# A change to a kernel

A Trainium2 kernel in raw Bass. Each change is traced through the code before it is run; then its result is given, and at the end why.

## The inputs

From the reference program:

~~~python
D_MODEL = 1024
BATCH = 1
SEQ = 512
DEPTH = 1
CHUNK = 64
PLE_DIM = 256
SG_BLOCK = 128
SG_GROUPS = 4
SG_WIDTH = 512
SG_GROUP_CH = SG_WIDTH // SG_GROUPS
SB_HEADS = 8
SB_HEAD_DIM = 64
SB_WIDTH = SB_HEADS * SB_HEAD_DIM
SB_QBLOCK = 128
IN_SIZES = (SG_WIDTH, SG_WIDTH, SB_WIDTH, SB_WIDTH, SB_WIDTH, D_MODEL, D_MODEL)
IN_PROJ_WIDTH = 2 * SG_WIDTH + 3 * SB_WIDTH + 2 * D_MODEL
IN_SPLITS = (SG_WIDTH, 2 * SG_WIDTH, 2 * SG_WIDTH + SB_WIDTH, 2 * SG_WIDTH + 2 * SB_WIDTH,
             2 * SG_WIDTH + 3 * SB_WIDTH, 2 * SG_WIDTH + 3 * SB_WIDTH + D_MODEL)
N_EXPERTS = 64
N_GROUPS = 8
TOPK_GROUPS = 4
TOP_K = 8
EXPERT_FF = 256
SHARED_FF = 256
ROUTED_SCALE = 2.5
MOE_BLOCK = 128
LN_EPS = 1e-5
DEEPNORM_ALPHA = (2.0 * DEPTH) ** 0.25
DEEPNORM_BETA = (8.0 * DEPTH) ** -0.25
kernel_name = "hybrid_sgmlp_stickbreak_moe_deepnorm"
_drawn_inputs = setup_inputs
def setup_inputs(seed: int = 0) -> dict:
    key = jax.random.key(seed)
    ks = jax.random.split(key, 26)
    L = DEPTH
    D = D_MODEL
    def nrm(k, shape, scale):
        return jax.random.normal(k, shape, jnp.float32) * scale
    return {
        "x": nrm(ks[0], (BATCH, SEQ, D), 1.0),
        "p": nrm(ks[1], (DEPTH, BATCH, SEQ, PLE_DIM), 1.0),
        "ln_in_g": 1.0 + nrm(ks[2], (D,), 0.02),
        "ln_in_b": nrm(ks[3], (D,), 0.02),
        "w_in": nrm(ks[4], (L, D, IN_PROJ_WIDTH), D ** -0.5),
        "sg_ln_g": 1.0 + nrm(ks[5], (L, SG_WIDTH), 0.02),
        "sg_ln_b": nrm(ks[6], (L, SG_WIDTH), 0.02),
        "sg_w_s": nrm(ks[7], (L, SG_GROUPS, SG_BLOCK, SG_BLOCK), SG_BLOCK ** -0.5),
        "sg_b_s": 1.0 + nrm(ks[8], (L, SG_GROUPS, SG_BLOCK), 0.1),
        "w_branch_a": nrm(ks[9], (L, SG_WIDTH, D), SG_WIDTH ** -0.5),
        "w_branch_b": nrm(ks[10], (L, SB_WIDTH, D), SB_WIDTH ** -0.5),
        "w_out": nrm(ks[11], (L, D, D), D ** -0.5 * DEEPNORM_BETA),
        "ln1_g": 1.0 + nrm(ks[12], (L, D), 0.02),
        "ln1_b": nrm(ks[13], (L, D), 0.02),
        "router_w": nrm(ks[14], (L, D, N_EXPERTS), D ** -0.5),
        "router_bias": nrm(ks[15], (L, N_EXPERTS), 0.01),
        "moe_w_gate": nrm(ks[16], (L, N_EXPERTS, D, EXPERT_FF), D ** -0.5),
        "moe_w_up": nrm(ks[17], (L, N_EXPERTS, D, EXPERT_FF), D ** -0.5),
        "moe_w_down": nrm(ks[18], (L, N_EXPERTS, EXPERT_FF, D), EXPERT_FF ** -0.5 * DEEPNORM_BETA),
        "sh_w_gate": nrm(ks[19], (L, D, SHARED_FF), D ** -0.5),
        "sh_w_up": nrm(ks[20], (L, D, SHARED_FF), D ** -0.5),
        "sh_w_down": nrm(ks[21], (L, SHARED_FF, D), SHARED_FF ** -0.5 * DEEPNORM_BETA),
        "ple_w_proj": nrm(ks[22], (L, PLE_DIM, D), PLE_DIM ** -0.5 * DEEPNORM_BETA),
        "ple_w_gate": nrm(ks[23], (L, D, D), D ** -0.5),
        "ln2_g": 1.0 + nrm(ks[24], (L, D), 0.02),
        "ln2_b": nrm(ks[25], (L, D), 0.02),
    }
def setup_inputs(seed=0):
    import zlib
    import numpy as np
    out = dict(_drawn_inputs(seed))
    spreads = {}
    factors = {'sg_ln_g': 3.49, 'sg_ln_b': 3.434, 'ln2_g': 2.854, 'ln2_b': 2.807}
    for name, (base, spread) in spreads.items():
        noise = np.random.default_rng([zlib.crc32(name.encode()), seed]).standard_normal(out[name].shape)
        drawn = base * np.exp(spread * noise) if base else spread * noise
        out[name] = __import__('jax').numpy.asarray(drawn.astype(out[name].dtype))
    for name, factor in factors.items():
        out[name] = (out[name] * factor).astype(out[name].dtype)
    return out
~~~

## The kernel

This version passes the check below. Parts that the changes do not touch are left out, as marked.

~~~python
from contextlib import ExitStack
from dataclasses import dataclass
import concourse.bass as bass
from concourse import mybir
P = 128
D = 1024
SEQ = 512
NT = SEQ // P
KD = D // P
SG = 512
SGG = 4
HEADS = 8
HD = 64
NE = 64
NGRP = 8
FF = 256
PLE = 256
# ... lines 18 to 22 left out
HC = 2048
# ... lines 24 to 43 left out
class Memory:
    def __init__(self, nc, base, cap):
        def at(name, shape, dtype, kib):
            return nc.alloc_sbuf_tensor_at(name, shape, dtype, offset=base + int(kib * KB))
        self.raw = at("raw", [P, NRAW, HC], F32, 0)
        self.w_hi = at("w_hi", [P, NSPLIT, HC], F32R, 16)
        self.w_lo = at("w_lo", [P, NSPLIT, HC], F32R, 48)
        self.act_hi = at("act_hi", [P, KD, SEQ], F32R, 80)
        self.act_lo = at("act_lo", [P, KD, SEQ], F32R, 96)
# ... lines 53 to 61 left out
        self.ln_g = at("ln_g", [P, D], F32, 168)
        self.ln_b = at("ln_b", [P, D], F32, 172)
# ... lines 64 to 85 left out
        self.peak = at("peak", [P, 1], F32, 205.875)
# ... lines 87 to 112 left out
        self.gu_raw = at("gu_raw", [P, 4, HC], F32, 112)
        self.dn_raw = at("dn_raw", [P, 2, HC], F32, 184)
        self.dn_hi = at("dn_hi", [P, 2, HC], F32R, 0)
        self.dn_lo = at("dn_lo", [P, 2, HC], F32R, 152)
# ... lines 117 to 121 left out
        self.hT_hi = at("hT_hi", [P, 2, 2 * cap], F32R, 100)
# ... lines 123 to 135 stand in the diff
    nc.gpsimd.memset(m.future_bf[:], 0.0).then_inc(base_set, 1)
# ... lines 137 to 151 left out
    rounds = -(-SEQ // cap)
# ... lines 153 to 162 left out
class NormSemaphores:
    def __init__(self, nc, ctx):
# ... lines 165 to 171 stand in the diff
        self.norms = 0
        self.links = 0
class RowNorm:
# ... lines 175 to 185 stand in the diff
    def stored(self, sp):
        sp.wait_ge(self.s.rows_out, 16 * (self.before + NT))
# ... lines 188 to 200 left out
    def deviate(self, act, t):
        act.wait_ge(self.s.moments, self.before + t + 1)
        deviation(self.nc, self.m, t).then_inc(self.s.rooted, 1)
    def finish(self, dve, t):
        dve.wait_ge(self.s.rooted, self.before + t + 1)
        scale_and_shift(self.nc, self.m, lambda ins: self.chained(dve, ins), t).then_inc(self.s.stats_done, 1)
    def centre(self, act, t):
        m = self.m
        act.wait_ge(self.s.stats_done, self.before + t + 1)
        self.nc.scalar.activation(m.x[:, t], m.x[:, t], ACT.Identity, bias=m.nmr[:, t],
                                  scale=m.rstd[:, t]).then_inc(self.s.scaled, 1)
# ... lines 212 to 230 stand in the diff
        dve.wait_ge(s.rooted, count)
        nc.vector.reciprocal(m.rstd[:, t], m.rstd[:, t]).then_inc(s.stats_done, 1)
        dve.wait_ge(s.scaled, count)
# ... lines 234 to 239 stand in the diff
    def view(self, t):
        b = self.banks[t % len(self.banks)]
        return self.ps[:, b:b + 2].rearrange("p b (k n) -> p (b k) n", n=P)
    def turn(self, pe, t):
        b = self.banks[t % len(self.banks)]
        pe.wait_ge(self.s.normed, self.before + t + 1)
        if t >= len(self.banks):
            pe.wait_ge(self.s.lo_done, self.before + t + 1 - len(self.banks))
        for k in range(KD):
            last = self.nc.tensor.transpose(self.ps[:, b + k // 4, (k % 4) * P:(k % 4 + 1) * P],
                                            self.m.x[:, t, k::KD], self.m.ident[:])
        last.then_inc(self.s.turned, 1)
    def high_part(self, act, t):
        act.wait_ge(self.s.turned, self.before + t + 1)
        self.nc.scalar.activation(self.m.act_hi[:, :, t * P:(t + 1) * P], self.view(t),
                                  ACT.Copy).then_inc(self.s.hi_done, 1)
    def low_part(self, dve, t):
        m = self.m
        dve.wait_ge(self.s.hi_done, self.before + t + 1)
        self.nc.vector.tensor_tensor(m.act_lo[:, :, t * P:(t + 1) * P], self.view(t),
                                     m.act_hi[:, :, t * P:(t + 1) * P].bitcast(F32),
                                     ALU.subtract).then_inc(self.s.lo_done, 1)
def dense_pieces(a):
    def columns(w, k, c, half):
        rows = k // 2
# ... lines 265 to 271 left out
        rows = "(p k) n -> p k n" if c < 2 else "(k p) n -> p k n"
        pieces.append(w.rearrange(rows, p=P)[:, :, (c % 2) * 512:(c % 2 + 1) * 512])
# ... lines 274 to 280 left out
class WeightRing:
# ... lines 282 to 284 left out
        self.loaded = [ctx.enter_context(nc.semaphore(f"{tag}_loaded{i}")) for i in range(self.slots)]
        self.hi_split = ctx.enter_context(nc.semaphore(f"{tag}_hi_split"))
        self.lo_split = ctx.enter_context(nc.semaphore(f"{tag}_lo_split"))
        self.freed = {}
    def load(self, sp, i):
        if i >= self.slots:
            sp.wait_ge(self.lo_split, i - self.slots + 1)
        dst = self.raw[i % self.slots].rearrange("p (k n) -> p k n", n=512)
        src = self.pieces[i]
        if not isinstance(src, tuple):
            sp.dma_start(dst, src).then_inc(self.loaded[i % self.slots], 16)
        else:
            sp.dma_start(dst[:, :, 0:FF], src[0]).then_inc(self.loaded[i % self.slots], 16)
            sp.dma_start(dst[:, :, FF:512], src[1]).then_inc(self.loaded[i % self.slots], 16)
    def loads_of(self, i):
        return 16 * sum(1 + isinstance(self.pieces[j], tuple) for j in range(i % self.slots, i + 1, self.slots))
    def split_hi(self, act, i):
        act.wait_ge(self.loaded[i % self.slots], self.loads_of(i))
        if i >= NSPLIT:
            act.wait_ge(*self.freed[i - NSPLIT])
        self.nc.scalar.activation(self.m.w_hi[:, i % NSPLIT], self.raw[i % self.slots],
                                  ACT.Copy).then_inc(self.hi_split, 1)
    def split_lo(self, eng, i, unit=None):
        eng.wait_ge(self.hi_split, i + 1)
        (unit or self.nc.vector).tensor_tensor(self.m.w_lo[:, i % NSPLIT], self.raw[i % self.slots],
                                     self.m.w_hi[:, i % NSPLIT].bitcast(F32),
                                     ALU.subtract).then_inc(self.lo_split, 1)
    def ready(self, pe, i):
        pe.wait_ge(self.lo_split, i + 1)
    def hi(self, i):
        return self.m.w_hi[:, i % NSPLIT].rearrange("p (k n) -> p k n", n=512)
    def lo(self, i):
        return self.m.w_lo[:, i % NSPLIT].rearrange("p (k n) -> p k n", n=512)
def product3(nc, out, x_hi, x_lo, w_hi, w_lo, first, last):
    nc.tensor.matmul(out, x_hi, w_hi, start=first, stop=False)
    nc.tensor.matmul(out, x_hi, w_lo, start=False, stop=False)
    return nc.tensor.matmul(out, x_lo, w_hi, start=False, stop=last)
class Expert:
    def __init__(self, r, quad, q):
        quad, q = quad + q // 4, q % 4
        self.r, self.quad, self.q = r, quad, q
        self.e = 4 * quad + q
        self.b = q % 2
        self.it = r * NE + self.e
        self.turn4 = r * (NE // 4) + quad + 1
        self.turn2 = r * (NE // 2) + 2 * quad + q // 2 + 1
    def next(self, n):
        return Expert(self.r, self.quad, self.q + n)
class FirstExperts:
    def __init__(self, nc, m, ctx, a, acc_odd_dram):
        def sem(name):
            return ctx.enter_context(nc.semaphore(f"moe_{name}"))
# ... lines 337 to 341 left out
    def load_half(self, sp, x, half):
        rows = self.weights[half][bass.ds(x.e, 1)].rearrange("o (p k) n -> p o (k n)", p=P)
# ... lines 344 to 353 left out
class MergedTurn:
    BANKS = (3, 5)
    def __init__(self, nc, m, ps, ctx):
        self.nc, self.m, self.ps = nc, m, ps
        self.turned, self.hi_done, self.lo_done, self.rows_in = (
            ctx.enter_context(nc.semaphore(f"merged_{n}")) for n in ("turned", "hi_done", "lo_done", "rows_in"))
# ... lines 360 to 362 left out
    def turn(self, pe, t):
        if t >= 2:
            pe.wait_ge(self.lo_done, t - 1)
        b = self.BANKS[t % 2]
        for k in range(KD):
            last = self.nc.tensor.transpose(self.ps[:, b + k // 4, (k % 4) * P:(k % 4 + 1) * P],
                                            self.m.merged[:, t, k::KD], self.m.ident[:])
        last.then_inc(self.turned, 1)
    def high_part(self, act, t):
        act.wait_ge(self.turned, t + 1)
        self.nc.scalar.activation(self.m.act_hi[:, :, t * P:(t + 1) * P], self.view(t), ACT.Copy).then_inc(self.hi_done, 1)
    def low_part(self, dve, t):
        dve.wait_ge(self.hi_done, t + 1)
        self.nc.vector.tensor_tensor(self.m.act_lo[:, :, t * P:(t + 1) * P], self.view(t),
                                     self.m.act_hi[:, :, t * P:(t + 1) * P].bitcast(F32),
                                     ALU.subtract).then_inc(self.lo_done, 1)
def mix_stage(nc, m, ps, stack, norm_semaphores, a, h0, ring, merged_turn, CAP):
    MAIN, SIDE, Z, TURN, YB = (0, 1), 2, (3, 4), (5, 6), 7
# ... lines 381 to 383 left out
    def sem(name):
        return stack.enter_context(nc.semaphore(f"mix_{name}"))
    half_used, projected, gelu_out, copied = sem("half_used"), sem("projected"), sem("gelu_out"), sem("copied")
# ... lines 387 to 397 left out
    norm = RowNorm(nc, m, ps, norm_semaphores, banks=(3, 5))
# ... lines 399 to 410 left out
        qb, last = divmod(p - 3, 4)
        return qb if p >= 3 and last == 3 else None
    def unit_bank(u):
        return FIRST_UNITS[u] if u < len(FIRST_UNITS) else MAIN[u % 2]
    def sync(sp):
        def load_rows(t):
# ... lines 417 to 424 stand in the diff
        sp.dma_start(m.sg_w[:], a["sg_w_s"][0].rearrange("g i j -> i g j")).then_inc(small_in, 16)
# ... lines 426 to 442 left out
    def gpsimd(pool):
        set_constants(nc, m, pool, base_set, constants_set, CAP)
    def tensor(pe):
# ... lines 446 to 454 left out
        def rows_unit(u, c, t, between=None):
            unit_start(u)
            for half in range(2):
# ... lines 458 to 467 left out
# ... lines 468 to 473 stand in the diff
# ... lines 474 to 483 left out
# ... lines 484 to 491 stand in the diff
# ... lines 492 to 578 left out
        def turn(s):
            pe.wait_ge(a_ready, s + 1)
            if s >= 2:
                pe.wait_ge(aT_ready, s - 1)
            for c in range(width(s) // P):
                last = nc.tensor.transpose(ps[:, TURN[s % 2], c * P:(c + 1) * P],
                                           m.sig_pos[s % 4][:, c * P:(c + 1) * P], m.ident[:])
            last.then_inc(a_turned, 1)
# ... lines 587 to 619 left out
    def scalar(act):
# ... lines 621 to 636 stand in the diff
            act.wait_ge(projected, u + 1)
# ... lines 638 to 707 left out
    def vector(dve):
# ... lines 709 to 713 left out
# ... lines 714 to 725 stand in the diff
        norm.low_part(dve, 2)
        norm.finish_on_vector(dve, 3)
# ... lines 728 to 834 left out
    MAIN = (7, 2)
    FIRST = DENSE_PIECES - 4
    def sem(name):
        return stack.enter_context(nc.semaphore(f"out_{name}"))
# ... lines 839 to 841 left out
    norm = RowNorm(nc, m, ps, norm_semaphores, banks=(0,))
    routing.rows_stored = (norm_semaphores.rows_out, 16 * (norm.before + NT))
    routing.row_norm, routing.products_done = norm, (summed, 2 * NT)
    def sync(sp):
        routing.load_router(sp)
        sp.wait_ge(*ring.freed[FIRST - 1])
        norm.load_affine(sp, a["ln1_g"][0], a["ln1_b"][0])
        early.load_gate_up(sp, Expert(0, 0, 0))
        ring.load(sp, FIRST + 4)
        ring.load(sp, FIRST + 5)
        sp.wait_ge(merged_turn.lo_done, NT)
        early.load_gate_up(sp, Expert(0, 0, 1))
        for t in range(NT):
            if t == NT - 1:
                sp.wait_ge(ring.lo_split, FIRST + 6)
                routing.load_down(sp)
            norm.store(sp, t, h1)
# ... lines 859 to 926 left out
    def gpsimd(pool):
        for t in range(NT - 1):
            norm.shift(pool, t)
            if t == 1:
                early.clear(pool, 0)
                early.store_zeros(pool)
                early.clear(pool, 1)
                routing.set_tags(pool)
    return Stage(sync, tensor, scalar, vector, gpsimd)
class Routing:
    LOGIT, SCORE, MAIN, POS = 0, 3, (5, 6, 1, 2), 7
# ... lines 938 to 942 left out
        def sem(name):
            return ctx.enter_context(nc.semaphore(f"route_{name}"))
        self.nc, self.m, self.ps, self.a, self.ring = nc, m, ps, a, ring
# ... lines 946 to 954 left out
        self.chain, self.index_base, self.rows_out = sem("chain"), sem("index_base"), sem("rows_out")
        self.links = 0
# ... lines 957 to 960 left out
    def load_down(self, sp):
        sp.dma_start(self.m.sh_down[:], self.a["sh_w_down"][0].rearrange("(p j) n -> p (j n)", p=P)) \
          .then_inc(self.down_in, 16)
# ... lines 964 to 972 left out
        nc, m, ps = self.nc, self.m, self.ps
# ... lines 974 to 979 left out
        nc, m, ps = self.nc, self.m, self.ps
# ... lines 981 to 986 left out
        nc, m, ps, ring = self.nc, self.m, self.ps, self.ring
# ... lines 988 to 997 left out
        nc, m, ps = self.nc, self.m, self.ps
# ... lines 999 to 1008 left out
        nc, m, ps = self.nc, self.m, self.ps
# ... lines 1010 to 1018 left out
        nc, m, ps = self.nc, self.m, self.ps
# ... lines 1020 to 1124 left out
        nc, m, ps = self.nc, self.m, self.ps
# ... lines 1126 to 1136 left out
    def add_rows(self, dve, t):
        m, b = self.m, self.SUM[t]
        dve.wait_ge(self.summed, t + 1)
        rows = m.x[:, t].rearrange("p (c n) -> p c n", n=512)
        self.nc.vector.scalar_tensor_tensor(out=rows, in0=rows, scalar=ALPHA, in1=self.ps[:, b:b + 2],
                                            op0=ALU.mult, op1=ALU.add).then_inc(self.acc_ready, 1)
def experts_stage(nc, m, ps, stack, a, h1, acc_dram, acc_odd_dram, CAP, early, routing, embedding):
    GU, HT, XT, Y, TAGS = (0, 1), 2, 3, 5, 7
    ROW_COLS, WEIGHT_COLS = 384, 416
    LEAD = 2
# ... lines 1147 to 1151 left out
    def sem(name):
# ... lines 1153 to 1158 stand in the diff
                                                       sem("get_ready"), sem("put_ready"))
# ... lines 1160 to 1162 left out
    h_turned, hT_hi, hT_lo, y_sum, y_ready = (sem("h_turned"), sem("hT_hi"), sem("hT_lo"), sem("y_sum"),
                                              sem("y_ready"))
    passed = sem("passed")
# ... lines 1166 to 1179 stand in the diff
        with eng.Fori(1, QUADS - 2) as quad:
            for q in range(4):
                step(Expert(r, quad, q))
# ... lines 1183 to 1188 stand in the diff
        def load_gate_up(x):
# ... lines 1190 to 1202 stand in the diff
                if at not in (0, -1, -2):
                    load_gate_up(x.next(2))
                if first and at == 0:
# ... lines 1206 to 1221 stand in the diff
        pe.sem_inc(x_turned, LEAD4)
    def tensor(pe):
        def locate(x):
            pe.wait_ge(hot_ready, x.it + 1)
            pe.wait_ge(found, x.it + LEAD)
# ... lines 1227 to 1330 left out
            locate_part(Expert(0, 0, q), WEIGHT_COLS + 8 * q, 3, located)
# ... lines 1332 to 1339 stand in the diff
            if half == 0:
# ... lines 1341 to 1350 stand in the diff
                                 ACT.Copy).then_inc(x_hi, 1)
        def silu(x):
            act.wait_ge(gu_sum, x.it + 1 + LEAD)
# ... lines 1354 to 1363 left out
        def put_list(x, at=99):
# ... lines 1365 to 1377 left out
        def body(r, first):
            if not first:
                for q in range(2):
                    split(Expert(r, 0, q), 0)
                    split(Expert(r, 0, q), 1)
# ... lines 1383 to 1394 stand in the diff
                    put_list(x)
                    scale_y(x, bank=XT)
                    return
                if at != 0:
                    split(x.next(1), 0)
                if at not in (0, 1, 2):
# ... lines 1401 to 1409 stand in the diff
                silu(x)
                split_x(x.next(1))
                if at not in (0, -3, -2):
# ... lines 1413 to 1419 stand in the diff
        act.wait_ge(*routing.products_done)
# ... lines 1421 to 1433 left out
        routing.copy_hT(act, 3)
# ... lines 1435 to 1442 stand in the diff
            nc.vector.tensor_tensor(m.onehot[:, x.b],
                                    m.slots[:, bass.ds(x.r * CAP, CAP)].unsqueeze(1).to_broadcast([P, NT, CAP]),
# ... lines 1445 to 1463 left out
        def list_rows(x):
            dve.wait_ge(found, x.it + 1 + LEAD)
            dve.wait_ge(x_turned, x.it - 4 + 1 + LEAD4)
            nc.vector.tensor_scalar(m.get_idx[x.q][0:CAP],
                                    m.found[0:CAP, bass.ds(x.e, 1), 0:1].rearrange("p o c -> p (o c)"),
                                    FAR, None, ALU.add).then_inc(get_ready, 1)
        def split(x, half):
# ... lines 1471 to 1479 stand in the diff
# ... lines 1480 to 1482 left out
        def times_up(x):
            dve.wait_ge(silu_out, x.it + 1)
# ... lines 1485 to 1490 left out
        def body(r, first):
            if not first:
# ... lines 1493 to 1500 left out
# ... lines 1501 to 1510 stand in the diff
                    split(x.next(1), 0)
                if at not in (0, -3, -2):
# ... lines 1513 to 1520 stand in the diff
                times_up(x)
                if first and at == 0:
                    routing.add_rows(dve, 2)
                if at != 0:
# ... lines 1525 to 1531 stand in the diff
            all_experts(dve, r, step)
        dve.sem_inc(found, LEAD)
        dve.sem_inc(x_lo, LEAD)
        dve.sem_inc(h_ready, LEAD)
        dve.sem_inc(gu_lo, 2 * LEAD)
# ... lines 1537 to 1561 left out
        routing.add_rows(dve, 1)
# ... lines 1563 to 1570 stand in the diff
            pool.wait_ge(get_ready, x.it + 1)
            pool.wait_ge(x_turned, x.it - 4 + 1 + LEAD4)
# ... lines 1573 to 1587 left out
        def body(r, first):
# ... lines 1589 to 1602 left out
            for b in range(2):
                pool.wait_ge(put[b], 16 * ((r + 1) * (NE // 2) + ZEROS[b]))
# ... lines 1605 to 1607 left out
# ... lines 1608 to 1615 stand in the diff
    def __init__(self, nc, m, ps, ctx, norm_semaphores, a, acc_dram, acc_odd_dram, out):
        def sem(name):
            return ctx.enter_context(nc.semaphore(f"ple_{name}"))
        self.nc, self.m, self.ps, self.a, self.norm_semaphores = nc, m, ps, a, norm_semaphores
        self.acc, self.out = (acc_dram, acc_odd_dram), out
        w = a["ple_w_gate"][0].rearrange("(p k) n -> p k n", p=P)
        self.ring = WeightRing(nc, m, ctx, "ple", [w[:, 4 * half:4 * half + 4, c * 512:(c + 1) * 512]
                                                   for c in range(2) for half in range(2)], m.ple_raw)
        self.p_in, self.pw_in, self.scattered = sem("p_in"), sem("pw_in"), sem("scattered")
        self.rows_in = [sem(f"rows_in{t}") for t in range(NT)]
        self.p_turned, self.pT_ready, self.p_sum, self.p_out = sem("p_turned"), sem("pT_ready"), sem("p_sum"), sem("p_out")
        self.row_sum, self.turned, self.hi_done, self.lo_done = (sem("row_sum"), sem("turned"), sem("hi_done"),
                                                                 sem("lo_done"))
        self.summed, self.gate_ready, self.gate_used, self.added = (sem("summed"), sem("gate_ready"),
# ... lines 1630 to 1665 stand in the diff
        nc, m, ps, ring, MAIN = self.nc, self.m, self.ps, self.ring, self.MAIN
        def turn(t):
            pe.wait_ge(self.row_sum, t + 1)
            if t >= 2:
                pe.wait_ge(self.lo_done, t - 1)
            b = self.TURN[t % 2]
            for k in range(KD):
                last = nc.tensor.transpose(ps[:, b + k // 4, (k % 4) * P:(k % 4 + 1) * P], m.x[:, t, k::KD], m.ident[:])
            last.then_inc(self.turned, 1)
# ... lines 1675 to 1682 left out
        for u in range(2 * NT):
# ... lines 1684 to 1686 left out
            if u >= 2:
                pe.wait_ge(self.p_out, u - 1)
            for j in range(2):
                last = nc.tensor.matmul(ps[:, MAIN[c]], m.pT[:, j, t * P:(t + 1) * P],
                                        m.p_w[:, j * D + c * 512:j * D + (c + 1) * 512],
                                        start=(j == 0), stop=(j == 1))
# ... lines 1693 to 1699 stand in the diff
                pe.wait_ge(self.p_out, 2 * NT - 1 + u)
            else:
                pe.wait_ge(self.gate_ready, u - 1)
            if c == 0:
                pe.wait_ge(self.lo_done, t + 1)
            for kk in range(KD):
                i = 2 * c + kk // 4
                if t == 0 and kk % 4 == 0:
                    ring.ready(pe, i)
                last = product3(nc, ps[:, MAIN[c]], m.act_hi[:, kk, t * P:(t + 1) * P],
# ... lines 1710 to 1719 stand in the diff
                                 ACT.Copy).then_inc(self.hi_done, 1)
        for t in range(NT):
            act.wait_ge(self.p_turned, t + 1)
            nc.scalar.activation(m.pT[:, :, t * P:(t + 1) * P],
# ... lines 1724 to 1733 stand in the diff
                act.wait_ge(self.summed, u + 1)
                if u >= 2:
# ... lines 1736 to 1768 stand in the diff
                dve.wait_ge(self.gate_used, u + 1)
                nc.vector.tensor_tensor(m.x[:, t, cols], m.x[:, t, cols], m.gate_out[:, c],
# ... lines 1771 to 1778 stand in the diff
                self.norm.finish(dve, t)
                self.norm.gain(dve, t)
def encoder_block(nc, a, out, CAP=SLOTS):
    h0 = nc.dram_tensor("h0_rows", [SEQ, D], F32, kind="Internal").ap()
    h1 = nc.dram_tensor("h1_rows", [SEQ, D], F32, kind="Internal").ap()
    acc_dram = nc.dram_tensor("residual_rows", [SEQ, D], F32, kind="Internal").ap()
    acc_odd_dram = nc.dram_tensor("odd_rows", [SEQ, D], F32, kind="Internal").ap()
    m = Memory(nc, (nc.sbuf_base + 31) // 32 * 32, CAP)
    with ExitStack() as ctx:
        ps = ctx.enter_context(nc.psum_tensor("ps", [P, 8, 512], F32))
        norm = NormSemaphores(nc, ctx)
        ring = WeightRing(nc, m, ctx, "dense", dense_pieces(a), [m.raw[:, i] for i in range(NRAW)])
# ... lines 1791 to 1793 left out
        embedding = Embedding(nc, m, ps, ctx, norm, a, acc_dram, acc_odd_dram, out[0])
# ... lines 1795 to 1799 left out
        def _(sp):
# ... lines 1801 to 1842 left out
~~~

## The check

Each version is built for the chip and then run in the instruction-level simulator with its race detector on. The run must end, and the outputs must be finite and agree with the reference within bounds. A version can fail by a data race, a semaphore race, a deadlock, NaN or inf, wrong values, a read of memory that it has not written, or a refusal by the build. The simulator fills memory that was never written with NaN and refuses most reads of bytes that still belong to an earlier tile.

## Change 1, to the kernel above

~~~diff
--- before.py
+++ after.py
@@ -123,13 +123,13 @@
         self.hT_lo = at("hT_lo", [P, 2, 2 * cap], F32R, 110)
         self.y = [at(f"y{i}", [P, D], F32, 102 + 4 * i) for i in range(2)]
         self.onehot = at("onehot", [P, 2, NT, cap], BF16, 181)
-        self.p = at("p_rows", [P, NT, PLE], F32, 112)
-        self.pT = at("pT", [P, 2, SEQ], F32, 116)
-        self.p_w = at("p_w", [P, HC], F32, 120)
-        self.gate_out = at("gate_out", [P, 2, 512], F32, 112)
+        self.p = at("p_rows", [P, NT, PLE], F32, 184)
+        self.pT = at("pT", [P, 2, SEQ], F32, 188)
+        self.p_w = at("p_w", [P, HC], F32, 192)
+        self.gate_out = at("gate_out", [P, 2, 512], F32, 184)
         self.pp = at("pp", [P, NT, D], F32, 0)
         self.x_odd = [at(f"x_odd{i}", [P, 2, D], F32, kib) for i, kib in enumerate((144, 176))]
-        self.ple_raw = [at(f"ple_raw{i}", [P, HC], F32, kib)[:] for i, kib in enumerate((128, 136, 184, 192))]
+        self.ple_raw = [at(f"ple_raw{i}", [P, HC], F32, kib)[:] for i, kib in enumerate((128, 136, 112, 120))]
 def set_constants(nc, m, pool, base_set, constants_set, cap):
     nc.gpsimd.memset(m.ident[:], 0.0).then_inc(base_set, 1)
     nc.gpsimd.memset(m.ident_bf[:], 0.0).then_inc(base_set, 1)
@@ -165,7 +165,7 @@
         def sem(name):
             return ctx.enter_context(nc.semaphore(f"norm_{name}"))
         self.rows_in = [sem(f"rows_in{t}") for t in range(NT)]
-        self.affine_in, self.rows_out = sem("affine_in"), sem("rows_out")
+        self.gain_in, self.shift_in, self.rows_out = sem("gain_in"), sem("shift_in"), sem("rows_out")
         self.moments, self.rooted, self.stats_done = sem("moments"), sem("rooted"), sem("stats_done")
         self.scaled, self.gained, self.normed, self.turned = sem("scaled"), sem("gained"), sem("normed"), sem("turned")
         self.hi_done, self.lo_done, self.chain = sem("hi_done"), sem("lo_done"), sem("chain")
@@ -175,11 +175,11 @@
     def __init__(self, nc, m, ps, s, banks=(0,)):
         self.nc, self.m, self.ps, self.s, self.banks = nc, m, ps, s, banks
         self.before = s.norms * NT
-        self.affine_count = 32 * (s.norms + 1)
+        self.affine_count = 16 * (s.norms + 1)
         s.norms += 1
     def load_affine(self, sp, gain, bias):
-        sp.dma_start(self.m.ln_g[:], gain.partition_broadcast(P)).then_inc(self.s.affine_in, 16)
-        sp.dma_start(self.m.ln_b[:], bias.partition_broadcast(P)).then_inc(self.s.affine_in, 16)
+        sp.dma_start(self.m.ln_g[:], gain.partition_broadcast(P)).then_inc(self.s.gain_in, 16)
+        sp.dma_start(self.m.ln_b[:], bias.partition_broadcast(P)).then_inc(self.s.shift_in, 16)
     def store(self, sp, t, rows):
         sp.wait_ge(self.s.normed, self.before + t + 1)
         sp.dma_start(rows[t * P:(t + 1) * P, :], self.m.x[:, t]).then_inc(self.s.rows_out, 16)
@@ -212,19 +212,19 @@
     def gain(self, dve, t):
         m = self.m
         if t == 0:
-            dve.wait_ge(self.s.affine_in, self.affine_count)
+            dve.wait_ge(self.s.gain_in, self.affine_count)
         dve.wait_ge(self.s.scaled, self.before + t + 1)
         self.nc.vector.tensor_tensor(m.x[:, t], m.x[:, t], m.ln_g[:], ALU.mult).then_inc(self.s.gained, 1)
     def shift(self, pool, t):
         m = self.m
         if t == 0:
-            pool.wait_ge(self.s.affine_in, self.affine_count)
+            pool.wait_ge(self.s.shift_in, self.affine_count)
         pool.wait_ge(self.s.gained, self.before + t + 1)
         self.nc.gpsimd.tensor_tensor(m.x[:, t], m.x[:, t], m.ln_b[:], ALU.add).then_inc(self.s.normed, 1)
     def finish_on_vector(self, dve, t):
         nc, m, s, count = self.nc, self.m, self.s, self.before + t + 1
         if t == 0:
-            dve.wait_ge(s.affine_in, self.affine_count)
+            dve.wait_ge(s.gain_in, self.affine_count)
         dve.wait_ge(s.moments, count)
         nc.vector.scalar_tensor_tensor(out=m.x[:, t], in0=m.x[:, t], scalar=m.mv[:, t, 0:1], in1=m.ln_g[:],
                                        op0=ALU.subtract, op1=ALU.mult).then_inc(s.scaled, 1)
@@ -234,6 +234,8 @@
         dve.wait_ge(s.stats_done, count)
         if t:
             dve.wait_ge(s.normed, count - 1)
+        else:
+            dve.wait_ge(s.shift_in, self.affine_count)
         dve.sem_inc(s.gained, 1)
         nc.vector.scalar_tensor_tensor(out=m.x[:, t], in0=m.x[:, t], scalar=m.rstd[:, t], in1=m.ln_b[:],
                                        op0=ALU.mult, op1=ALU.add).then_inc(s.normed, 1)
@@ -417,8 +419,8 @@
             sp.dma_start(m.x[:, t], a["x"][0][t * P:(t + 1) * P, :]).then_inc(norm_semaphores.rows_in[t], 16)
         load_rows(0)
         norm.load_affine(sp, a["ln_in_g"], a["ln_in_b"])
+        ring.load(sp, 0)
         load_rows(1)
-        ring.load(sp, 0)
         ring.load(sp, 1)
         load_rows(2)
         load_rows(3)
@@ -468,6 +470,26 @@
                 if half == 0 and between is not None:
                     norm.turn(pe, between)
             last.then_inc(projected, 1)
+        def first_unit(between):
+            for i in range(2):
+                w_hi, w_lo = ring.hi(i), ring.lo(i)
+                rows = [(m.act_hi[:, 4 * i + k, 0:P], m.act_lo[:, 4 * i + k, 0:P]) for k in range(4)]
+                if i == 0:
+                    pe.wait_ge(norm_semaphores.hi_done, 1)
+                pe.wait_ge(ring.hi_split, i + 1)
+                for k, (hi, _) in enumerate(rows):
+                    nc.tensor.matmul(ps[:, unit_bank(0)], hi, w_hi[:, k], start=(i == 0 and k == 0), stop=False)
+                ring.ready(pe, i)
+                for k, (hi, _) in enumerate(rows):
+                    nc.tensor.matmul(ps[:, unit_bank(0)], hi, w_lo[:, k], start=False, stop=False)
+                if i == 0:
+                    pe.wait_ge(norm_semaphores.lo_done, 1)
+                for k, (_, lo) in enumerate(rows):
+                    last = nc.tensor.matmul(ps[:, unit_bank(0)], lo, w_hi[:, k], start=False,
+                                            stop=(i == 1 and k == 3))
+                if i == 0:
+                    norm.turn(pe, between)
+            last.then_inc(projected, 1)
         def features_unit(u, c, f):
             unit_start(u)
             for half in range(2):
@@ -484,8 +506,8 @@
             last.then_inc(projected, 1)
         pe.wait_ge(constants_set, 1)
         norm.turn(pe, 0)
-        norm.turn(pe, 1)
-        for t, between in enumerate((None, 2, 3, None)):
+        first_unit(1)
+        for t, between in ((1, 2), (2, 3), (3, None)):
             pe.wait_ge(norm_semaphores.lo_done, t + 1)
             rows_unit(t, 0, t, between)
         pe.wait_ge(small_in, 64)
@@ -621,16 +643,16 @@
         act.wait_ge(base_set, 8)
         nc.scalar.activation(m.peak[:], m.eps[:], ACT.Sqrt)
         norm.deviate(act, 0)
-        norm.deviate(act, 1)
         ring.split_hi(act, 0)
         norm.high_part(act, 0)
+        norm.deviate(act, 1)
         ring.split_hi(act, 1)
         norm.high_part(act, 1)
+        norm.deviate(act, 2)
         ring.split_hi(act, 2)
-        norm.deviate(act, 2)
+        norm.high_part(act, 2)
+        norm.deviate(act, 3)
         ring.split_hi(act, 3)
-        norm.deviate(act, 3)
-        norm.high_part(act, 2)
         norm.high_part(act, 3)
         for u in range(8):
             t = u % 4
@@ -714,12 +736,14 @@
         def rows_statistics(t):
             dve.wait_ge(norm_semaphores.rows_in[t], 16)
             norm.statistics(dve, t)
-        for t in range(2):
-            rows_statistics(t)
-            norm.finish_on_vector(dve, t)
-        for t in range(2):
-            ring.split_lo(dve, t)
-            norm.low_part(dve, t)
+        rows_statistics(0)
+        norm.finish_on_vector(dve, 0)
+        rows_statistics(1)
+        ring.split_lo(dve, 0)
+        norm.low_part(dve, 0)
+        norm.finish_on_vector(dve, 1)
+        ring.split_lo(dve, 1)
+        norm.low_part(dve, 1)
         rows_statistics(2)
         norm.finish_on_vector(dve, 2)
         rows_statistics(3)
@@ -1153,6 +1177,7 @@
         return stack.enter_context(nc.semaphore(f"moe_{name}"))
     gu_in, put, cleared = early.gu_in, early.put, early.cleared
     dn_in = [sem(f"dn_in{b}") for b in range(2)]
+    dn_end = [sem(f"dn_end{b}") for b in range(2)]
     gu_hi, gu_lo = sem("gu_hi"), sem("gu_lo")
     dn_hi, dn_lo = sem("dn_hi"), sem("dn_lo")
     hot_ready, located, found, get_ready, put_ready = (sem("hot_ready"), sem("located"), sem("found"),
@@ -1166,14 +1191,17 @@
     rows_located, rows_found = sem("rows_located"), sem("rows_found")
     peak = [None]
     embedding.begin()
-    def rounds(eng, body):
+    def rounds(eng, body, finish):
         eng.wait_ge(routing.peak_ready, 1)
         peak[0] = eng.value_load(m.peak_i[0:1, 0:1], min_val=0, max_val=SEQ)
         body(0, True)
+        with eng.If(peak[0] <= CAP):
+            finish(eng)
         with eng.If(peak[0] > CAP):
             with eng.Fori(1, ROUNDS) as r:
                 with eng.If(peak[0] > r * CAP):
                     body(r, False)
+            finish(eng)
     def all_experts(eng, r, step):
         for q in range(4):
             step(Expert(r, 0, q), q)
@@ -1183,6 +1211,8 @@
         for quad in (QUADS - 2, QUADS - 1):
             for q in range(4):
                 step(Expert(r, quad, q), 4 * (quad - QUADS) + q)
+    def down_raw(x, at):
+        return m.gu_raw[:, at + 2] if at in (-2, -1) else m.dn_raw[:, x.b]
     def x_banks():
         return ps[:, XT:XT + 2, 0:4 * CAP]
     def sync(sp):
@@ -1190,13 +1220,17 @@
             for half in range(2):
                 sp.wait_ge(gu_lo, 2 * x.it + half - 4 + 1 + 2 * LEAD)
                 early.load_half(sp, x, half)
-        def load_down(x):
-            sp.wait_ge(dn_lo, x.it - 2 + 1 + LEAD)
-            sp.dma_start(m.dn_raw[:, x.b:x.b + 1],
+        def load_down(x, at):
+            if at in (-2, -1):
+                sp.wait_ge(gu_lo, 2 * x.it - at - 1 + 2 * LEAD)
+            else:
+                sp.wait_ge(dn_lo, x.it - 2 + 1 + LEAD)
+            sp.dma_start(down_raw(x, at).unsqueeze(1),
                          w_down[bass.ds(x.e, 1)].rearrange("o (p j) n -> p o (j n)", p=P)) \
-              .then_inc(dn_in[x.b], 16)
+              .then_inc(dn_end[at + 2] if at in (-2, -1) else dn_in[x.b], 16)
         def body(r, first):
             if not first:
+                sp.wait_ge(dn_lo, r * NE + LEAD)
                 for q in range(3):
                     load_gate_up(Expert(r, 0, q))
             def step(x, at=99):
@@ -1206,16 +1240,21 @@
                     sp.wait_ge(routing.weighed, 1)
                     sp.wait_ge(got[0], 16)
                     sp.wait_ge(got[1], 16)
-                load_down(x)
+                load_down(x, at)
             all_experts(sp, r, step)
             with sp.If(peak[0] <= (r + 1) * CAP):
+                sp.wait_ge(dn_lo, (r + 1) * NE - 3 + LEAD)
+                embedding.load_p(sp)
+                sp.wait_ge(gu_lo, 2 * ((r + 1) * NE) - 1 + 2 * LEAD)
+                embedding.load_weights(sp, 0)
+                sp.wait_ge(dn_lo, (r + 1) * NE - 2 + LEAD)
+                embedding.load_p_weights(sp)
                 sp.wait_ge(gu_lo, 2 * ((r + 1) * NE) + 2 * LEAD)
-                embedding.load_p(sp)
-                sp.wait_ge(y_sum, (r + 1) * NE - 1 + LEAD)
-                embedding.load_weights(sp)
+                embedding.load_weights(sp, 1)
+                sp.wait_ge(dn_lo, (r + 1) * NE - 1 + LEAD)
+                embedding.load_weights(sp, 2)
         load_gate_up(Expert(0, 0, 2))
-        rounds(sp, body)
-        embedding.sync(sp)
+        rounds(sp, body, embedding.sync)
     def prime(pe):
         pe.sem_inc(gu_sum, LEAD)
         pe.sem_inc(y_sum, LEAD)
@@ -1332,8 +1371,7 @@
         routing.down(pe, 1)
         locate(Expert(0, 0, 2))
         locate(Expert(0, 0, 3))
-        rounds(pe, body)
-        embedding.tensor(pe)
+        rounds(pe, body, embedding.tensor)
     def scalar(act):
         def split(x, half):
             act.wait_ge(gu_in[x.b][half], 16 * x.turn2)
@@ -1341,10 +1379,13 @@
                 act.wait_ge(gu_sum, x.it - 2 + 1 + LEAD)
             nc.scalar.activation(m.w_hi[:, 2 * x.b + half], m.gu_raw[:, 2 * x.b + half],
                                  ACT.Copy).then_inc(gu_hi, 1)
-        def split_down(x):
-            act.wait_ge(dn_in[x.b], 16 * x.turn2)
+        def split_down(x, at=99):
+            if at in (-2, -1):
+                act.wait_ge(dn_end[at + 2], 16 * (x.r + 1))
+            else:
+                act.wait_ge(dn_in[x.b], 16 * (x.turn2 - x.r))
             act.wait_ge(y_sum, x.it - 2 + 1 + LEAD)
-            nc.scalar.activation(m.dn_hi[:, x.b], m.dn_raw[:, x.b], ACT.Copy).then_inc(dn_hi, 1)
+            nc.scalar.activation(m.dn_hi[:, x.b], down_raw(x, at), ACT.Copy).then_inc(dn_hi, 1)
         def split_x(x):
             act.wait_ge(x_turned, x.it + 1 + LEAD4)
             nc.scalar.activation(m.xgT_hi[:, x.b].rearrange("p (c n) -> p c n", c=2), x_banks(),
@@ -1383,12 +1424,12 @@
                 split_x(Expert(r, 0, 0))
             def step(x, at=99):
                 if at == -1:
-                    split_down(x.next(-1))
                     scale_y(x.next(-3))
                     put_list(x.next(-1))
+                    split_down(x.next(-1), -2)
                     split_hT(x.next(-1))
                     scale_y(x.next(-2))
-                    split_down(x)
+                    split_down(x, -1)
                     silu(x)
                     split_hT(x)
                     scale_y(x.next(-1))
@@ -1401,9 +1442,6 @@
                     scale_y(x.next(-3))
                 if at != 0:
                     put_list(x.next(-1), at - 1 if first else 99)
-                if at == -2:
-                    split_down(x.next(-1))
-                if at != 0:
                     split(x.next(1), 1)
                 if first and at in (1, 2):
                     routing.store_rows(act, 1 + at)
@@ -1413,7 +1451,6 @@
                     list_rows(x.next(3))
                 if at != 0:
                     split_hT(x.next(-1))
-                if at not in (0, -2):
                     split_down(x.next(-1))
             all_experts(act, r, step)
         act.sem_inc(y_ready, LEAD)
@@ -1435,8 +1472,7 @@
         split_x(Expert(0, 0, 0))
         routing.store_rows(act, 0)
         routing.store_rows(act, 1)
-        rounds(act, body)
-        embedding.scalar(act)
+        rounds(act, body, embedding.scalar)
     def vector(dve):
         def one_hot(x):
             dve.wait_ge(located, x.it - 1 + LEAD)
@@ -1471,9 +1507,9 @@
             dve.wait_ge(gu_hi, 2 * x.it + half + 1)
             nc.vector.tensor_tensor(m.w_lo[:, 2 * x.b + half], m.gu_raw[:, 2 * x.b + half],
                                     m.w_hi[:, 2 * x.b + half].bitcast(F32), ALU.subtract).then_inc(gu_lo, 1)
-        def split_down(x):
+        def split_down(x, at=99):
             dve.wait_ge(dn_hi, x.it + 1)
-            nc.vector.tensor_tensor(m.dn_lo[:, x.b], m.dn_raw[:, x.b], m.dn_hi[:, x.b].bitcast(F32),
+            nc.vector.tensor_tensor(m.dn_lo[:, x.b], down_raw(x, at), m.dn_hi[:, x.b].bitcast(F32),
                                     ALU.subtract).then_inc(dn_lo, 1)
         def split_x(x):
             dve.wait_ge(x_hi, x.it + 1)
@@ -1501,10 +1537,10 @@
                 split_x(Expert(r, 0, 0))
             def step(x, at=99):
                 if at == -1:
-                    split_down(x.next(-1))
+                    split_down(x.next(-1), -2)
                     split_hT(x.next(-1))
                     times_up(x)
-                    split_down(x)
+                    split_down(x, -1)
                     split_hT(x)
                     return
                 if at != 0:
@@ -1513,8 +1549,6 @@
                     find(x.next(3))
                 if not -5 <= at <= -1:
                     one_hot(x.next(5))
-                if at == -2:
-                    split_down(x.next(-1))
                 if at != 0:
                     split(x.next(1), 1)
                 split_x(x.next(1))
@@ -1525,7 +1559,6 @@
                     split_hT(x.next(-1))
                     if first and at in (1, 2):
                         dve.wait_ge(routing.rows_out, 32 * at)
-                if at not in (0, -2):
                     split_down(x.next(-1))
                 if first and at == 1:
                     routing.add_rows(dve, 3)
@@ -1563,8 +1596,7 @@
         split(Expert(0, 0, 1), 0)
         split(Expert(0, 0, 1), 1)
         one_hot(Expert(0, 0, 4))
-        rounds(dve, body)
-        embedding.vector(dve)
+        rounds(dve, body, embedding.vector)
     def gpsimd(pool):
         last_token = pool.to_reg(SEQ - 1)
         def gather(x):
@@ -1608,8 +1640,7 @@
         early.clear(pool, 3)
         for q in range(4):
             gather(Expert(0, 0, q))
-        rounds(pool, body)
-        embedding.gpsimd(pool)
+        rounds(pool, body, embedding.gpsimd)
     return Stage(sync, tensor, scalar, vector, gpsimd, prime)
 class Embedding:
     MAIN, TURN, PT = (0, 1), (3, 5), (2, 7)
@@ -1630,36 +1661,30 @@
                                                                     sem("gate_used"), sem("added"))
     def begin(self):
         self.norm = RowNorm(self.nc, self.m, self.ps, self.norm_semaphores)
+        self.links = None
     def turned_view(self, t):
         b = self.TURN[t % 2]
         return self.ps[:, b:b + 2].rearrange("p b (k n) -> p (b k) n", n=P)
     def load_p(self, sp):
-        m, a = self.m, self.a
-        sp.dma_start(m.p[:], a["p"][0, 0].rearrange("(t p) d -> p t d", p=P)).then_inc(self.p_in, 16)
-        sp.dma_start(m.p_w[:], a["ple_w_proj"][0].rearrange("(p j) n -> p (j n)", p=P)).then_inc(self.pw_in, 16)
-    def load_weights(self, sp):
-        self.ring.load(sp, 0)
-        self.ring.load(sp, 1)
+        sp.dma_start(self.m.p[:], self.a["p"][0, 0].rearrange("(t p) d -> p t d", p=P)).then_inc(self.p_in, 16)
+    def load_p_weights(self, sp):
+        sp.dma_start(self.m.p_w[:], self.a["ple_w_proj"][0].rearrange("(p j) n -> p (j n)", p=P)).then_inc(self.pw_in, 16)
+    def load_weights(self, sp, i):
+        self.ring.load(sp, i)
     def sync(self, sp):
         m = self.m
         sp.wait_ge(self.scattered, 1)
         for t in range(NT):
             sp.dma_start(m.x[:, t], self.acc[0][t * P:(t + 1) * P, :]).then_inc(self.rows_in[t], 16)
             sp.dma_start(m.x_odd[t // 2][:, t % 2], self.acc[1][t * P:(t + 1) * P, :]).then_inc(self.rows_in[t], 16)
-            if t == 1:
-                self.ring.load(sp, 2)
-                self.ring.load(sp, 3)
+            if t == 0:
+                self.load_weights(sp, 3)
         self.norm.load_affine(sp, self.a["ln2_g"][0], self.a["ln2_b"][0])
         for t in range(NT):
             self.norm.store(sp, t, self.out)
         self.norm.stored(sp)
     def gpsimd(self, pool):
-        nc, m = self.nc, self.m
         pool.sem_inc(self.scattered, 1)
-        self.ring.split_lo(pool, 0, nc.gpsimd)
-        for t in range(NT):
-            pool.wait_ge(self.rows_in[t], 32)
-            nc.gpsimd.tensor_tensor(m.x[:, t], m.x[:, t], m.x_odd[t // 2][:, t % 2], ALU.add).then_inc(self.row_sum, 1)
         for t in range(NT - 1):
             self.norm.shift(pool, t)
     def tensor(self, pe):
@@ -1693,7 +1718,6 @@
             last.then_inc(self.p_sum, 1)
             if u == 5:
                 turn(0)
-        turn(1)
         for u in range(2 * NT):
             t, c = divmod(u, 2)
             if u < 2:
@@ -1710,10 +1734,15 @@
                                 m.act_lo[:, kk, t * P:(t + 1) * P], ring.hi(i)[:, kk % 4],
                                 ring.lo(i)[:, kk % 4], kk == 0, kk == KD - 1)
             last.then_inc(self.summed, 1)
-            if c == 1 and t + 2 < NT:
-                turn(t + 2)
+            if c == 0 and t + 1 < NT:
+                turn(t + 1)
     def scalar(self, act):
         nc, m, ps, ring = self.nc, self.m, self.ps, self.ring
+        def copy_pp(u):
+            t, c = divmod(u, 2)
+            act.wait_ge(self.p_sum, u + 1)
+            nc.scalar.activation(m.pp[:, t, c * 512:(c + 1) * 512], ps[:, self.MAIN[c]],
+                                 ACT.Copy).then_inc(self.p_out, 1)
         def high_part(t):
             act.wait_ge(self.turned, t + 1)
             nc.scalar.activation(m.act_hi[:, :, t * P:(t + 1) * P], self.turned_view(t),
@@ -1724,10 +1753,17 @@
                                  ps[:, self.PT[t % 2], 0:2 * P].rearrange("p (j n) -> p j n", n=P),
                                  ACT.Copy).then_inc(self.pT_ready, 1)
         ring.split_hi(act, 0)
+        copy_pp(0)
         ring.split_hi(act, 1)
+        copy_pp(1)
+        copy_pp(2)
+        ring.split_hi(act, 2)
+        copy_pp(3)
+        copy_pp(4)
+        copy_pp(5)
         high_part(0)
-        high_part(1)
-        ring.split_hi(act, 2)
+        copy_pp(6)
+        copy_pp(7)
         ring.split_hi(act, 3)
         for t in range(NT):
             for u in (2 * t, 2 * t + 1):
@@ -1736,33 +1772,38 @@
                     act.wait_ge(self.added, u - 1)
                 nc.scalar.activation(m.gate_out[:, u % 2], ps[:, self.MAIN[u % 2]],
                                      ACT.Sigmoid).then_inc(self.gate_ready, 1)
-            if t + 2 < NT:
-                high_part(t + 2)
+                if u == 2 * t and t + 1 < NT:
+                    high_part(t + 1)
             self.norm.deviate(act, t)
             if t < NT - 1:
                 self.norm.centre(act, t)
     def vector(self, dve):
         nc, m, ps, ring = self.nc, self.m, self.ps, self.ring
+        if self.links is None:
+            self.links = self.norm_semaphores.links
+        self.norm_semaphores.links = self.links
+        def add_rows(t):
+            dve.wait_ge(self.rows_in[t], 32)
+            nc.vector.tensor_tensor(m.x[:, t], m.x[:, t], m.x_odd[t // 2][:, t % 2], ALU.add).then_inc(self.row_sum, 1)
         def low_part(t):
             dve.wait_ge(self.hi_done, t + 1)
             nc.vector.tensor_tensor(m.act_lo[:, :, t * P:(t + 1) * P], self.turned_view(t),
                                     m.act_hi[:, :, t * P:(t + 1) * P].bitcast(F32),
                                     ALU.subtract).then_inc(self.lo_done, 1)
-        for t in range(NT):
-            for c in range(2):
-                dve.wait_ge(self.p_sum, 2 * t + c + 1)
-                nc.vector.tensor_copy(m.pp[:, t, c * 512:(c + 1) * 512], ps[:, self.MAIN[c]]).then_inc(self.p_out, 1)
-            if t == 2:
-                dve.wait_ge(ring.lo_split, 1)
-                ring.split_lo(dve, 1)
-                low_part(0)
+        ring.split_lo(dve, 0)
+        ring.split_lo(dve, 1)
         ring.split_lo(dve, 2)
-        low_part(1)
+        add_rows(0)
+        low_part(0)
+        add_rows(1)
         ring.split_lo(dve, 3)
         for t in range(NT):
             for c in range(2):
                 u = 2 * t + c
                 cols = slice(c * 512, (c + 1) * 512)
+                if c == 0:
+                    dve.wait_ge(self.row_sum, t + 1)
+                dve.wait_ge(self.p_out, u + 1)
                 dve.wait_ge(self.gate_ready, u + 1)
                 nc.vector.tensor_tensor(m.gate_out[:, c], m.gate_out[:, c], m.pp[:, t, cols],
                                         ALU.mult).then_inc(self.gate_used, 1)
@@ -1771,8 +1812,10 @@
                                         ALU.add).then_inc(self.added, 1)
                 dve.wait_ge(self.added, u + 1)
                 self.norm.half_statistics(dve, t, c)
-            if t + 2 < NT:
-                low_part(t + 2)
+                if c == 0 and t + 1 < NT:
+                    low_part(t + 1)
+                    if t + 2 < NT:
+                        add_rows(t + 2)
             if t == NT - 1:
                 self.norm.finish_on_vector(dve, t)
             else:
~~~

### Trace

1. Hunks in order.
 - Memory: p moves to 184 KiB, pT to 188, p_w to 192, gate_out to 184. The ple_raw slots become 128, 136, 112, 120.
 - NormSemaphores and RowNorm: `affine_in` splits into `gain_in` and `shift_in`, with count 16 per norm.
 - mix sync: `ring.load(sp, 0)` moves before rows 1.
 - mix tensor: `first_unit(1)` replaces `turn(1)` plus the t=0 unit. Scalar and vector are reordered.
 - experts: `dn_end`, `down_raw`; finish moves inside `If`; new loads at the end of SP's body; split_down is re-placed.
 - Embedding: Pool's row add and split go to DVE, pp copies go to ACT, and `turn(t+1)` follows c == 0.

2. Affine semaphores. The norms wait for 16, 32 and 48, and each norm issues one gain and one bias DMA. In mix, `finish_on_vector(0)` reads ln_g after gain_in and ln_b after `dve.wait_ge(s.shift_in, ...)`. For t=3 in the later norms, is ln_b read without shift_in? It waits `normed` count-1, which Pool's shift 2 raises after Pool waited shift_in at t=0. Closed. Gain and bias raise separate semaphores, each by one whole DMA per norm, so partial increments of these two transfers cannot mix below the wait.

3. Mix start, PE against ACT and DVE.
 - ACT runs deviate 0, split_hi 0, high 0, deviate 1, split_hi 1, high 1, deviate 2, split_hi 2, high 2, deviate 3, split_hi 3, high 3.
 - DVE runs stats 0, finish 0, stats 1, split_lo 0, low 0, finish 1, split_lo 1, low 1, stats 2, finish 2, stats 3, low 2, finish 3.
 - PE's turn(0) needs normed 1, from finish 0. At i=0, first_unit needs hi_done 1, hi_split 1, lo_split 1 and lo_done 1, all raised before DVE's finish 1. turn(1) needs normed 2, hence rooted 2; ACT's deviate 1 follows high 0, which needs only turned 1.
 - At i=1 it needs hi_split 2 and lo_split 2; ACT issues split_hi 1 before high 1, and DVE's split_lo 1 follows finish 1.
 - turn(2) needs normed 3 and lo_done 1. finish 2 needs rooted 3, from deviate 2 after high 1 (turned 2). low 2 needs hi_done 3 behind split_hi 2; piece 2's load in the two-slot raw ring needs lo_split 1, already there. finish 3 needs rooted 4, from deviate 3 after high 2. No cycle.

4. first_unit's data. Does it read a half-written operand? `hi` is read after hi_done 1, `w_hi` after hi_split i+1, `w_lo` after lo_split i+1, `lo` after lo_done 1. act_hi columns 0:P are t=0's. Start is set on the first matmul only and stop on the last, 24 matmuls in one bank. The Trainium skill's PSUM page states that a start matmul clears the bits of its own bank only, so turn(1) in banks 5 and 6 leaves the sum alone if unit 0's bank differs. FIRST_UNITS is left out; but the old order already wrote unit 0 without waiting for turn 1's banks to be read, and turn(2) refills 3 and 4 without waiting for unit 0's copy. Later rows units find lo_split 2 already observed by PE.

5. Down weights of experts 62 and 63. gu_raw covers 112 to 144, slots of 8 KiB; expert 62 (b=0) uses slots 0 and 1, expert 63 slots 2 and 3.
 - at=-2: the wait is 2·62+2-1+4 = 125+4, which is gate half 0 of 62 split. Slot 0 is free.
 - at=-1: 2·63+1-1+4 = 126+4, half 1 of 62. Slot 1 is free.
 - load_gate_up is skipped at -2 and -1, so nothing else lands there. ACT and DVE both call `split_down(x.next(-1), -2)` for 62 and `(x, -1)` for 63, so they pick the same slots.
 - Shape: `[P, HC].unsqueeze(1)` is [128,1,2048], as the source.

6. Counts. dn_in[b] now gets 31 loads per round, not 32; `16 * (x.turn2 - x.r)` gives 31r+k. dn_end gets one per round: 16·(r+1). In a later round SP waits `dn_lo` at r·64+LEAD before refilling slots 0 and 1, so expert 63's down data has been read.

7. Reordered steps at the end. At -2, split_down(61) now follows split_hT(61), as in ordinary steps. Could ACT hang at -1 with scale_y(60) and put_list(62) ahead of split_down(62)? split_down(62) already waits for y_sum of expert 60. DVE finished down 60 and hT 60 in step -3, so PE can form it. put_list's body is left out; its lookups were made several steps earlier.

8. Embedding loads over expert buffers.
 - p at 184 to 188 lies in dn_raw[0], last read for expert 60: wait 64-3 = 61. p_w at 192 to 200 is dn_raw[1], expert 61: wait 62.
 - Weight 0 at 128 is slot 2: gu_lo 127. Weight 1 at 136: 128. Weight 2 at 112 holds down 62: dn_lo 63.
 - Weight 3 at 120 holds down 63; it is loaded after `scattered`, reached only once Pool's puts completed, behind y of 63 and so behind its dn_lo.
 - pT (188 to 192) is written after p_turned, itself behind p_in and dn_lo 61. gate_out over p is written after `summed`, behind every p transpose on PE. pp at 0 to 16 lies over dn_hi; p_sum follows all expert matmuls in PE order, and the skill's tensor page states that matmuls complete in program order.

9. Embedding progress.
 - ACT: pT copies, split 0, pp 0, split 1, pp 1-2, split 2, pp 3-5, high 0, pp 6-7, split 3. DVE: lo 0-2, add 0, low 0, add 1, lo 3.
 - PE u=5 needs p_out 4, then turn(0) needs row_sum 1. high 0 follows; u=6 and 7 need p_out 5 and 6, both raised before high 0.
 - Gate u=0 needs p_out 7 and lo_done 1; turn(1) needs row_sum 2. u=1 needs lo_split 4, which DVE reaches before its loop.
 - ACT: gate 0, high 1, gate 1, deviate 0, centre 0. DVE: u=0, low 1, add 2, u=1, finish 0, gain 0. PE u=2 needs lo_done 2 and gate_ready 1, then turn(2) needs row_sum 3 and lo_done 1.
 - Last trip: t=2 makes low 3 from turn(3); t=3 makes none. No wait points backwards.

10. Same-engine hazards on DVE: add_rows is followed by a `row_sum` wait before x is updated, and `p_out` u+1 guards pp. x is updated only after gate_ready, behind turn(t)'s read.

11. finish emitted twice. Only one `If` runs. Counts come from fixed `before` values; the DVE link counter is restored by `self.norm_semaphores.links = self.links`, so both copies wait on the same values. begin() sets None before the first call.

12. Forecast: no failure was found. The riskiest new access is the down load of expert 63 into gu_raw slot 1 and weight 3's later reuse of it, closed by gu_lo 126+4 and by `sp.wait_ge(self.scattered, 1)`. Left-out PE and put_list lines remain a small risk. The version is expected to pass.

Verdict before the run: it passes the check (chance of passing: 85 in 100).

### Result

The version was refused by the build.

~~~text
negative_wait: it waits on a semaphore against a negative constant, or a register that may be negative, for which a chip waits for ever: leave such a wait out: ['Activation_tmp_7125', 'Activation_tmp_7182', 'Activation_tmp_7292', 'Activation_tmp_7379', 'Activation_tmp_7505', 'Activation_tmp_7554', 'Activation_tmp_7591', 'Activation_tmp_7651', 'Activation_tmp
loaded_wait: it waits on a semaphore against a value that is loaded from memory and that nothing bounds; a chip waits for ever on a negative one: load it with value_load(min_val=, max_val=), which asserts them, or wait against max(value, 0): ['Activation_tmp_7125', 'Activation_tmp_7182', 'Activation_tmp_7292', 'Activation_tmp_7379', 'Activation_tmp_7505', 'Activation_tmp_7554', 'Activation_tmp_7591', 'Activation_tmp_7651', 'Activation_tmp
~~~

## Trying a fix

Both texts name the same Activation instructions (7125, 7182, ...; both lists are cut): waits against registers that the build cannot prove non-negative. The change's only wait that subtracts one register from another is ACT's `act.wait_ge(dn_in[x.b], 16 * (x.turn2 - x.r))`. `turn2` holds `32 * r`, so the true count is `31 * r + 2 * quad + q // 2 + 1`, never negative. In the round loop, however, `x.r` is a register, and its subtraction likely leaves the result without a provable lower bound. Other printed waits subtract only constants, as `x.it - 2 + 1 + LEAD`. The repair can supply the same count as a sum of non-negative multiples. Restoring `16 * x.turn2` would overcount the 31 loads per round. `Expert` already builds its counts this way, so the sum belongs there.

~~~diff
--- before.py
+++ after.py
@@ -331,4 +331,5 @@
         self.turn4 = r * (NE // 4) + quad + 1
         self.turn2 = r * (NE // 2) + 2 * quad + q // 2 + 1
+        self.down_turn = r * (NE // 2 - 1) + 2 * quad + q // 2 + 1
     def next(self, n):
         return Expert(self.r, self.quad, self.q + n)
@@ -1384,5 +1385,5 @@
                 act.wait_ge(dn_end[at + 2], 16 * (x.r + 1))
             else:
-                act.wait_ge(dn_in[x.b], 16 * (x.turn2 - x.r))
+                act.wait_ge(dn_in[x.b], 16 * x.down_turn)
             act.wait_ge(y_sum, x.it - 2 + 1 + LEAD)
             nc.scalar.activation(m.dn_hi[:, x.b], down_raw(x, at), ACT.Copy).then_inc(dn_hi, 1)
~~~

The wait keeps its value, 31 transfers per earlier round plus this round's turn, but no register is subtracted. Round 0 still gives `turn2`, and memory and semaphore order are unchanged. The multiplier 31 in a register expression is a small new risk. The larger one is that the build refusal hid the run: the moved buffers, the doubled finish and the left-out lines have not yet been exercised. A pass is more likely than not. Chance of passing: 77 in 100.

The patched version passed the check.

The pass confirms that this one wait drew the refusal and that the rest of the change satisfies the check; the patched version was not run on a chip. The awaited count is the same before and after, so the patch makes a correct number acceptable to the build and orders nothing anew: it only quiets the check, and no wait had a wrong or negative value to mend. It gives up no overlap and no part of the change, and no printed line calls for another mend.

## Why change 1 failed

The deciding rule comes from the message: the build must be able to exclude a negative value for a register that a wait compares against, and a value that happens never to be negative is not enough. How the build derives its bound is not shown; that it loses it at the register subtraction rests on the repair. Before the change, `16 * x.turn2` subtracted no register, which protected this wait.

On a chip. The build refuses this version, so no program exists and nothing reaches a chip.

The trace in hindsight. Step 6 left the deciding question out. It worked out "31r+k", found the count right and closed there, without asking whether the build can bound the expression that yields it. The printed code showed the difference: `body(r, False)` runs under `eng.Fori(1, ROUNDS) as r`, quad comes from another Fori, and the change's other waits on r or quad combine them by positive multiples and subtract constants at most.

Step 12 named the gu_raw reuse as the riskiest access and never weighed how the wait operands are formed; its forecast that this version would pass was wrong. The arithmetic in step 6 itself stands: 31 loads for each bank in a round, as the patched version still counts them.

To carry over. When a change puts a wait inside a register loop, check how its value is written as well as what it equals: a loop register subtracted from an expression containing it may be refused as possibly negative, where the collected form with positive coefficients passed here. For a loaded value the message also names `value_load` with bounds, or a wait against `max(value, 0)`.
